# A change to a kernel

A Trainium2 kernel in raw Bass. Each change is traced through the code before it is run; then its result is given, and at the end why.

## The inputs

From the reference program:

~~~python
D_MODEL = 1024
BATCH = 1
SEQ = 512
DEPTH = 1
HEAD_DIM = 64
D_MIX = D_MODEL
D_MOBA = D_MIX // 2
D_RET = D_MIX - D_MOBA
N_HEADS_MOBA = D_MOBA // HEAD_DIM
N_HEADS_RET = D_RET // HEAD_DIM
N_PROJ = 3 * D_MOBA + 4 * D_RET
MOBA_BLOCK = 256
MOBA_TOPK = 3
Q_BLOCK = 128
RET_CHUNK = 256
REL_BUCKETS = 32
REL_MAX_DIST = 128
ROPE_BASE = 10000.0
D_FF = ((8 * D_MODEL // 3 + 255) // 256) * 256
CONV_WIDTH = 3
EPS = 1e-6
NEG = -1e30
kernel_name = 'hybrid_moba_retention_block'
_drawn_inputs = setup_inputs
def setup_inputs(seed: int = 0) -> dict:
    key = jax.random.key(seed)
    ks = jax.random.split(key, 12)
    L = DEPTH
    def nrm(k, shape, scale):
        return jax.random.normal(k, shape, jnp.float32) * scale
    return {
        'x': nrm(ks[0], (BATCH, SEQ, D_MODEL), 1.0),
        'norm_mix_pre': 1.0 + nrm(ks[1], (L, D_MODEL), 0.05),
        'w_in': nrm(ks[2], (L, D_MODEL, N_PROJ), D_MODEL ** -0.5),
        'rel_bias': nrm(ks[3], (REL_BUCKETS, N_HEADS_MOBA), 0.5),
        'w_out': nrm(ks[4], (L, D_MIX, D_MODEL), D_MIX ** -0.5),
        'norm_mix_post': 1.0 + nrm(ks[5], (L, D_MODEL), 0.05),
        'norm_ffn_pre': 1.0 + nrm(ks[6], (L, D_MODEL), 0.05),
        'w_up': nrm(ks[7], (L, D_MODEL, 2 * D_FF), D_MODEL ** -0.5),
        'conv_w': nrm(ks[8], (L, CONV_WIDTH, 2 * D_FF), CONV_WIDTH ** -0.5),
        'conv_b': nrm(ks[9], (L, 2 * D_FF), 0.02),
        'w_down': nrm(ks[10], (L, D_FF, D_MODEL), D_FF ** -0.5),
        'norm_ffn_post': 1.0 + nrm(ks[11], (L, D_MODEL), 0.05),
    }
def setup_inputs(seed=0):
    import zlib
    import numpy as np
    out = dict(_drawn_inputs(seed))
    spreads = {}
    factors = {'conv_b': 3.396}
    for name, (base, spread) in spreads.items():
        noise = np.random.default_rng([zlib.crc32(name.encode()), seed]).standard_normal(out[name].shape)
        drawn = base * np.exp(spread * noise) if base else spread * noise
        out[name] = __import__('jax').numpy.asarray(drawn.astype(out[name].dtype))
    for name, factor in factors.items():
        out[name] = (out[name] * factor).astype(out[name].dtype)
    return out
~~~

## The kernel

This version passes the check below. Parts that the changes do not touch are left out, as marked.

~~~python
import math
from contextlib import ExitStack
import concourse.bass as bass
import numpy as np
from concourse import mybir
F32 = mybir.dt.float32
F32R = mybir.dt.float32r
ALU = mybir.AluOpType
ACT = mybir.ActivationFunctionType
AX = mybir.AxisListType
P = 128
SEQ, D = 512, 1024
HD = 64
HEADS = 8
DMIX = HEADS * HD
PAIRS = HEADS // 2
DFF = 2816
FT = DFF // P
KT = D // P
ST = SEQ // P
EPS = 1e-6
# ... lines 22 to 24 left out
KA, QA, VA, KR, QR, VR, GR = range(7)
NU = 7
OUT0 = NU * PAIRS
UP0 = OUT0 + 2 * KT
DOWN0 = UP0 + 2 * FT
SWEEP = FT // 2
LAST_UNIT = DOWN0 + 2 * SWEEP
SLOTS = 4
def slot_of(n):
    if n < OUT0:
# ... lines 35 to 47 stand in the diff
    if POOL_FROM <= n < POOL_TO:
        return n + 1 - POOL_FROM
    return n + 1 if n < POOL_FROM else n + 1 - (POOL_TO - POOL_FROM)
def at_turn(f, n, i, per_turn):
    if isinstance(i, int):
        return f(n + i * per_turn)
    a, b = f(n + per_turn), f(n + 2 * per_turn)
    return (b - a) * i + (2 * a - b)
def window(dram, head, rows):
    return bass.AP(dram, head * VEC, [[1, P], [VEC, rows], [1, SEQ]])
def build(nc, x, norm_mix_pre, w_in, rel_bias, w_out, norm_mix_post, norm_ffn_pre, w_up,
          conv_w, conv_b, w_down, norm_ffn_post, rotary, decay, onehot, out):
    ctx = ExitStack()
    with ctx:
        def sb(name, shape, dt=F32):
            return ctx.enter_context(nc.sbuf_tensor(name, shape, dt))
        def sem(name):
            return ctx.enter_context(nc.semaphore(name))
# ... lines 66 to 71 left out
        ident = sb("ident", [P, P])
# ... lines 73 to 81 left out
        neghalf = sb("neghalf", [P, 8])
        sumsq = sb("sumsq", [P, 16])
        meansq = sb("meansq", [P, 16])
        rstd = sb("rstd", [P, 16])
        osum = sb("osum", [P, 2 * ST, 2])
        negmax = sb("negmax", [P, HEADS])
        rowsum = sb("rowsum", [P, HEADS])
        rowinv = sb("rowinv", [P, HEADS])
# ... lines 90 to 94 left out
        work = sb("work", [P, 11776])
        def part(at, n):
            return work[:, at:at + n]
# ... lines 98 to 103 stand in the diff
        gate = part(4608, 512)
        rotc, rots = part(5120, 512), part(5632, 512)
# ... lines 106 to 116 left out
        ojunk = part(6144, 512)
# ... lines 118 to 120 left out
        djunk = part(FT * SEQ, 512)
# ... lines 122 to 124 left out
        bank = [ctx.enter_context(nc.psum_tensor(f"bank{b}", [P, 512], F32)) for b in range(8)]
        UNIT_BANK = [0, 1, 0, 1, 0, 1, 7]
        S_BANK, T_BANK, YA_BANK, YR_BANK = (2, 3), (4, 5), 6, 7
        O_BANK = [(0, 1), (5, 6), (2, 3), (4, 7)]
        H_BANK = [(2, 3), (4, 5), (6, 7), (2, 3)] + O_BANK
        UP_BANK = [0, 1, 5, 6]
        DOWN_BANK = [(2, 3, 4, 7), (0, 1, 5, 6)]
        x_loaded = [sem(f"x_loaded{s}") for s in range(ST)]
        raw_loaded = [sem(f"raw_loaded{s}") for s in range(SLOTS)]
# ... lines 134 to 151 left out
        w_hi, w_lo, w_lo_pool, unit_done = sem("w_hi"), sem("w_lo"), sem("w_lo_pool"), sem("unit_done")
        def lo_sem(n):
            return w_lo_pool if POOL_FROM <= n < POOL_TO else w_lo
        evacuated = sem("evacuated")
        swapped, cos_done, sin_done, rotated = sem("swapped"), sem("cos_done"), sem("sin_done"), sem("rotated")
        gate_tanh, gate_sigmoid, gate_ready = sem("gate_tanh"), sem("gate_sigmoid"), sem("gate_ready")
        aq_double, rq_double = sem("aq_double"), sem("rq_double")
# ... lines 159 to 165 stand in the diff
        r_sum, r_neg, r_centered, r_sq = sem("r_sum"), sem("r_neg"), sem("r_centered"), sem("r_sq")
# ... lines 167 to 173 stand in the diff
        f_hi, f_lo = sem("f_hi"), sem("f_lo")
        down_rows, down_gained, down_added = sem("down_rows"), sem("down_gained"), sem("down_added")
# ... lines 176 to 179 left out
        w_down_v = w_down[0].rearrange("(k p) n -> p k n", p=P)
        bias_dram = nc.dram_tensor("bias_vectors", (HEADS, VEC), F32, kind="Internal")
        def width(t):
            return P * (t + 1)
# ... lines 184 to 188 left out
        def _(sp):
            def load_x(s):
                sp.dma_start(xs[:, s, :], x[0, s * P:(s + 1) * P, :]).then_inc(x_loaded[s], 16)
            def load(n, i, per_turn, source, k_major=True):
                c = slot_of(n)
                if not (isinstance(i, int) and freed_at(n + i * per_turn) == 0):
                    m = n if isinstance(i, int) else n + per_turn
                    last_unit = freed_at(m + (i * per_turn if isinstance(i, int) else 0)) - 1
                    sp.wait_ge(lo_sem(last_unit), at_turn(lambda k: lo_count(freed_at(k) - 1), n, i, per_turn))
                    if not isinstance(i, int):
                        sp.sem_inc(load_granted, 1)
                dst = raw[:, c, :]
                if k_major:
                    dst = dst.rearrange("p (k n) -> p k n", n=source.shape[-1])
                sp.dma_start(dst, source).then_inc(raw_loaded[c], 16)
            def load_turn(i, j0=0, j1=NU):
# ... lines 205 to 212 stand in the diff
            load_x(3)
            sp.wait_ge(const_set, 2)
            sp.dma_start(relb[0:BUCKETS, :], rel_bias).then_inc(relb_loaded, 16)
            sp.dma_start(oneh, onehot).then_inc(oneh_loaded, 16)
            sp.dma_start(convrows[:, 0:3, :], conv_w[0].rearrange("j (t p) -> t j p", p=P)).then_inc(taps_loaded, 16)
            sp.dma_start(convrows[:, 3, :], conv_b[0].rearrange("(t p) -> t p", p=P)).then_inc(cbias_loaded, 16)
            load_turn(0, 2, 4)
            sp.dma_start(rot[:], rotary).then_inc(rot_loaded, 16)
            sp.dma_start(gains[:, 1, :], norm_mix_post[0].partition_broadcast(P)).then_inc(gains1_loaded, 16)
            load_turn(0, 4, NU)
            with sp.Fori(1, PAIRS) as i:
                load_turn(i)
            for n in range(2 * KT):
                load(OUT0 + n, 0, 0, w_out_v[:, n % KT, :], k_major=False)
            with sp.Fori(0, SWEEP) as i:
                for j in range(4):
                    side, half = j % 2, j // 2
                    load(UP0 + j, i, 4, w_up_v[:, :, bass.ds(side * DFF + half * P + i * (2 * P), P)])
# ... lines 231 to 237 stand in the diff
            for s in range(ST):
                for half in range(2):
                    sp.wait_ge(down_added, 2 * s + half + 1)
                    sp.dma_start(out[0, s * P:(s + 1) * P, half * 512:half * 512 + 512],
                                 finished(s, half)).then_inc(out_stored, 16)
            sp.wait_ge(out_stored, 16 * 2 * ST)
        @block.gpsimd
        def _(pool):
            pool.memset(neghalf[:], -0.5).then_inc(const_set, 1)
# ... lines 247 to 249 left out
            pool.memset(ident[:], 0.0).then_inc(ident_set, 1)
            pool.wait_ge(ident_set, 1)
            pool.affine_select(out=ident[:], in_=ident[:], compare_op=ALU.not_equal, fill=1.0, base=0,
                               pattern=[[-1, P]], channel_multiplier=1).then_inc(ident_set, 1)
            pool.wait_ge(ident_set, 2)
            def row_rstd(t, src):
                nc.gpsimd.tensor_scalar(meansq[:, t:t + 1], src, 1.0 / D, EPS, ALU.mult, ALU.add).then_inc(ms_done, 1)
                pool.wait_ge(ms_done, t + 1)
# ... lines 258 to 269 stand in the diff
                pool.wait_ge(w_hi, n + 1)
                nc.gpsimd.tensor_tensor(ws[:, c, 1, :], raw[:, c, :], ws[:, c, 0, :].bitcast(F32),
                                        ALU.subtract).then_inc(w_lo_pool, 1)
            def x_rstd(s):
                pool.wait_ge(sq_done, s + 1)
                row_rstd(s, sumsq[:, s:s + 1])
            x_rstd(0)
            x_rstd(1)
            split_lo(0)
# ... lines 279 to 284 stand in the diff
            def group_rstd(k):
                pool.wait_ge(r_var, k + 1)
                nc.gpsimd.tensor_scalar(gms[:], gvar[:], 1.0 / HD, EPS, ALU.mult, ALU.add).then_inc(r_ms, 1)
                pool.wait_ge(r_ms, k + 1)
                nc.gpsimd.tensor_tensor(grstd[:], gms[:], neghalf[:], ALU.pow).then_inc(r_rstd, 1)
            def rotary_sum(i, side):
                pool.wait_ge(sin_done, 2 * i + side + 1)
                nc.gpsimd.tensor_tensor(rotc, rotc, rots, ALU.add).then_inc(rotated, 1)
            def double_keys(keys, hi, signal, i, last_lo):
                pool.wait_ge(hi, 2 * i + 1)
                pool.wait_ge(w_lo_pool, lo_count(last_lo))
                for h in range(2):
                    own, other = slice(HD * h, HD * h + HD), slice(HD * (1 - h), HD * (1 - h) + HD)
                    nc.gpsimd.tensor_copy(keys[other, h, :], keys[own, h, :]).then_inc(signal, 1)
                    pool.wait_ge(signal, 2 * i + h + 1)
            for i in range(PAIRS):
# ... lines 301 to 307 stand in the diff
                if i:
                    pool.wait_ge(r_decayed, 8 * i)
                pool.dma_start(dtab, window(decay.tensor, 2 * i, 2)).then_inc(dtab_loaded, 16)
                split_lo(NU * i + 5)
# ... lines 312 to 333 left out
        def _(pe):
# ... lines 335 to 337 left out
            def turn_rows(t):
                banks = H_BANK[t]
                pe.wait_ge(h_rows, t + 1)
                for half in range(2):
                    if t == 3:
                        pe.wait_ge(h_lo, 2)
                    for k in range(4):
                        c = (4 * half + k) * P
                        ins = nc.tensor.transpose(bank[banks[half]][:, k * P:(k + 1) * P],
                                                  hrow[:, t % 2, c:c + P], ident[:])
                    ins.then_inc(h_turned, 1)
            def column_unit(n, dst, m0, m1, part=slice(0, SEQ), finish=True):
                c = slot_of(n)
                for m in range(m0, m1):
                    k, p = divmod(m, 3)
                    cols = slice(k * P, (k + 1) * P)
                    ins = three(dst[:, part], ws[:, c, 0, cols], ws[:, c, 1, cols], hT[:, 0, k, part], hT[:, 1, k, part],
                                p, m == 0, m == 23)
                if m1 == 24 and finish:
                    ins.then_inc(unit_done, 1)
# ... lines 358 to 360 left out
            FRONT, BACK = slice(0, SEQ // 2), slice(SEQ // 2, SEQ)
# ... lines 362 to 378 left out
            def ret_values(k):
                pe.wait_ge(evacuated, 2 * k + 2)
                pe.wait_ge(a_probsT, 8 * k + 8)
                for t in range(ST):
                    ins = nc.tensor.transpose(bank[T_BANK[0]][:, t * P:(t + 1) * P], vR[:, t * P:(t + 1) * P], ident[:])
# ... lines 384 to 396 left out
            def ret_mix(k, u):
# ... lines 398 to 402 left out
                for mt in range(3 - nt, 4):
                    c = packed(mt) + nt * P - (SEQ - width(mt))
                    ins = nc.tensor.matmul(bank[YR_BANK][:, (2 * nt + h) * HD:(2 * nt + h + 1) * HD],
# ... lines 406 to 409 left out
            def ret_turn_out(k):
                pe.wait_ge(r_normed, 1 * k + 1)
                for t in range(ST):
                    ins = nc.tensor.transpose(bank[YR_BANK][:, t * P:(t + 1) * P],
                                              centered[:, t * P:(t + 1) * P], ident[:])
                ins.then_inc(r_turned, 1)
            def moba_values(i, first):
# ... lines 417 to 420 left out
                for t in range(ST):
                    ins = nc.tensor.transpose(bank[T_BANK[1]][:, t * P:(t + 1) * P], vA[:, t * P:(t + 1) * P], ident[:])
                ins.then_inc(vA_turned, 1)
            def moba_scores(i, u, first):
                h, qt = u // 4, u % 4
# ... lines 426 to 432 left out
                rows = slice(HD * h, HD * h + HD)
                dst, tile, wide = bank[S_BANK[u % 2]][:, 0:width(qt)], slice(qt * P, (qt + 1) * P), slice(SEQ - width(qt), SEQ)
                nc.tensor.matmul(dst, qsA[:, h, tile], ksA[:, h, wide], start=True, stop=False)
# ... lines 436 to 442 stand in the diff
                    pe.wait_ge(a_probsT, 8 * i + u - 1)
                for t in range(qt + 1):
# ... lines 445 to 459 stand in the diff
                    project(i, r // 3, 8 * (r % 3), 8 * (r % 3) + 8)
                    if not first:
# ... lines 462 to 467 left out
                for u in range(12):
# ... lines 469 to 476 left out
                        moba_mix(i, u - 3, first)
                    if u < 8:
# ... lines 479 to 484 stand in the diff
            warm(4)
            turn_rows(1)
            pe.wait_ge(h_lo, 4)
            pe.wait_ge(w_lo_pool, 1)
            column_unit(0, bank[0], 0, 24, FRONT, False)
            turn_rows(2)
# ... lines 491 to 495 left out
            for j in range(4):
                ins = nc.tensor.transpose(bank[4][:, j * 2 * FT:(j + 1) * 2 * FT], convrows[:, j, :],
                                          ident[0:2 * FT, 0:2 * FT])
            ins.then_inc(conv_turned, 1)
# ... lines 500 to 503 left out
            for b, lo, hi in ((5, 0, 512), (6, 512, VEC)):
                ins = nc.tensor.matmul(bank[b][0:HEADS, 0:hi - lo], relb[:], oneh[:, lo:hi], start=True, stop=True)
# ... lines 506 to 512 left out
            def out_rows(pass_, m0, m1):
                for m in range(m0, m1):
                    k, r = divmod(m, 12)
                    n = OUT0 + pass_ * KT + k
                    s, half, p = 2 * pass_ + r // 6, r // 3 % 2, r % 3
                    if r == 0:
                        pe.wait_ge(lo_sem(n), lo_count(n))
                        if pass_ == 0 and k < PAIRS:
                            pe.wait_ge(a_ylo, k + 1)
                        if pass_ == 0 and k >= PAIRS:
                            pe.wait_ge(r_ylo, k - PAIRS + 1)
                    rows = slice(s * P, (s + 1) * P)
                    c = slot_of(n)
                    ins = three(bank[O_BANK[s][half]][:], yT[:, 0, k, rows], yT[:, 1, k, rows],
                                ws[:, c, 0, half * 512:half * 512 + 512], ws[:, c, 1, half * 512:half * 512 + 512],
                                p, k == 0 and p == 0, k == KT - 1 and p == 2)
                    if r == 11:
                        ins.then_inc(unit_done, 1)
                    if r == 5 and k == KT - 1:
                        ins.then_inc(o_rows, 1)
# ... lines 533 to 535 left out
            for r in range(10):
                if r == 0:
                    ret_values(k)
                if r >= 2:
# ... lines 540 to 568 stand in the diff
            with pe.Fori(1, SWEEP) as i:
                for j in range(4):
                    pe.wait_ge(w_lo, 4 * i + lo_count(UP0 + j))
                    pe.wait_ge(tap0, 4 * i + (j - 3))
                    column_unit(UP0 + j, bank[UP_BANK[j]], 0, 24)
            def down_product(sweep, c, kk, s, start, stop):
                cols, rows = slice(kk * 512, kk * 512 + 512), slice(s * P, (s + 1) * P)
                for p in range(3):
                    ins = three(bank[DOWN_BANK[sweep][s]][:], yT[:, 0, 2 * c + kk, rows], yT[:, 1, 2 * c + kk, rows],
                                ws[:, c, 0, cols], ws[:, c, 1, cols], p, start and p == 0, stop and p == 2)
                return ins
            def down_unit(sweep, n0, q, i, start):
                pe.wait_ge(w_lo, 2 * i + lo_count(n0 + q))
                pe.wait_ge(f_lo, 4 * i + (2 * (n0 - DOWN0 + q) + 2))
                for kk in range(2):
                    for s in range(ST):
                        ins = down_product(sweep, slot_of(n0 + q), kk, s, start and kk == 0, False)
                ins.then_inc(unit_done, 1)
            for sweep in range(2):
                first = DOWN0 + sweep * SWEEP
# ... lines 589 to 595 stand in the diff
                    for q in range(2):
# ... lines 597 to 620 stand in the diff
            def h_evacuate(t):
                banks = H_BANK[t]
                s = t % ST
                for half in range(2):
                    act.wait_ge(h_turned, 2 * t + half + 1)
                    nc.scalar.activation(hT[:, 0, 4 * half:4 * half + 4, s * P:(s + 1) * P],
                                         bank[banks[half]][:].rearrange("p (k c) -> p k c", k=4),
                                         ACT.Copy).then_inc(h_hi, 1)
            def row_squares(t):
                if t:
                    act.wait_ge(sq_done, t)
                nc.scalar.activation(junk, xs[:, t % ST, :], ACT.Square, accum_out=sumsq[:, t:t + 1]).then_inc(sq_done, 1)
            def x_in(s):
                act.wait_ge(x_loaded[s], 16)
# ... lines 635 to 648 stand in the diff
            for b, lo, hi in ((5, 0, 512), (6, 512, VEC)):
                nc.scalar.activation(bvec[:, lo:hi], bank[b][0:HEADS, 0:hi - lo], ACT.Copy, scale=8.0).then_inc(bvec_ready, 1)
            def stack_hi(src, keys, queries, side, signal):
                for h in range(2):
                    own = slice(HD * h, HD * h + HD)
                    if side == 0:
                        ins = nc.scalar.activation(keys[own, h, ::-1], src[own, :], ACT.Copy)
                    else:
                        ins = nc.scalar.activation(queries[own, h, :], src[own, :], ACT.Copy)
                ins.then_inc(signal, 1)
            def evacuate(i, j, dst, first):
                act.wait_ge(unit_done, at_turn(lambda n: n + 1, j, i, NU))
                nc.scalar.activation(dst, bank[UNIT_BANK[j]][:], ACT.Copy).then_inc(evacuated, 1)
            def swap_halves(i, j, first):
                act.wait_ge(unit_done, at_turn(lambda n: n + 1, j, i, NU))
                if j == QR or not first:
                    act.wait_ge(rotated, 2 * i + (j - KR))
                for b in range(4):
                    src = 32 * (b ^ 1)
                    ins = nc.scalar.activation(rots[32 * b:32 * b + 32, :], bank[UNIT_BANK[j]][src:src + 32, :], ACT.Copy)
# ... lines 669 to 672 left out
            def moba_stack(i, side, first):
                act.wait_ge(unit_done, at_turn(lambda n: n + 1, KA + side, i, NU))
# ... lines 675 to 677 left out
            def ret_stack(i, side, first):
                act.wait_ge(rotated, 2 * i + side + 1)
# ... lines 680 to 682 left out
            def mixer_turn(i, first):
                for r in range(9):
# ... lines 685 to 688 left out
                                             ACT.Copy).then_inc(vR_ready, 1)
                    if r == 3:
# ... lines 691 to 697 stand in the diff
                        evacuate(i, VA, vA[:, ::-1], first)
                    if u == 1:
                        if not first:
                            act.wait_ge(a_pv, 8 * i)
                        act.wait_ge(vA_turned, 1 * i + 1)
                        nc.scalar.activation(vArow, bank[T_BANK[1]][:].rearrange("p (t c) -> p t c", t=ST),
                                             ACT.Copy).then_inc(vA_ready, 1)
                    if 2 <= u < 10:
                        v = u - 2
                        w = width(v % 4)
                        act.wait_ge(a_turned, 8 * i + v + 1)
                        if v >= 2:
                            act.wait_ge(a_pv, 8 * i + v - 1)
# ... lines 711 to 720 stand in the diff
                    if u == 3:
                        swap_halves(i, KR, first)
                    if u == 6:
                        swap_halves(i, QR, first)
# ... lines 725 to 732 left out
                        ret_stack(i, 0, first)
                    if u == 9:
# ... lines 735 to 741 stand in the diff
            mixer_turn(0, True)
            with act.Fori(1, PAIRS) as i:
# ... lines 744 to 751 left out
            nc.scalar.activation(squares, centered, ACT.Square).then_inc(r_sq, 1)
            split_hi(OUT0 + 8)
            act.wait_ge(r_gated, PAIRS)
            nc.scalar.activation(yT[:, 0, KT - 1, :], gated, ACT.Copy).then_inc(r_yhi, 1)
            split_hi(OUT0 + 9)
            def out_squares(s):
# ... lines 758 to 764 stand in the diff
                row_squares(ST + s)
            for k in range(KT):
                split_hi(OUT0 + KT + k + 2)
                if k == 0:
                    act.wait_ge(o_rows, 1)
                    out_squares(0)
                    act.wait_ge(unit_done, OUT0 + KT)
# ... lines 772 to 774 left out
                if k == 3:
                    x_squares(1)
                if k == 5:
                    h_evacuate(ST)
                if k == 7:
                    h_evacuate(ST + 1)
            act.wait_ge(o_rows, 2)
            out_squares(2)
# ... lines 783 to 791 stand in the diff
                t = 2 * i + ((FT if j % 2 else 0) + j // 2)
                dst = (cb if j % 2 else ca)[:, j // 2, :]
                act.wait_ge(unit_done, 4 * i + (UP0 + j + 1))
                if not first:
                    act.wait_ge(f_ready, 2 * i + (j // 2 - 1))
                def col(tap):
                    c = 2 * FT * tap + t
                    return conv[:, c:c + 1] if isinstance(c, int) else conv[:, bass.ds(c, 1)]
                nc.scalar.activation(dst, bank[UP_BANK[j]][:], ACT.Identity, scale=col(2), bias=col(3)).then_inc(tap2, 1)
                if j % 2:
                    act.wait_ge(tap0, 4 * i + j)
                    nc.scalar.activation(ca[:, j // 2, :], ca[:, j // 2, :], ACT.Gelu_apprx_tanh).then_inc(gelu_done, 1)
            def f_split_hi(n0, q, i):
                for kk in range(2):
                    k0 = 2 * ((n0 - DOWN0) % SWEEP + q) + kk
                    k = 4 * i + k0
                    src = fT[:, k, :] if isinstance(k, int) else fT[:, bass.ds(k, 1), :].rearrange("p o c -> p (o c)")
                    nc.scalar.activation(yT[:, 0, 2 * slot_of(n0 + q) + kk, :], src, ACT.Copy).then_inc(f_hi, 1)
            def down_squares(sweep):
# ... lines 811 to 822 stand in the diff
                if j >= 2:
                    split_hi(UP0 + 2 + j)
                up_post(0, j, True)
            with act.Fori(1, SWEEP - 1) as i:
                for j in range(4):
                    split_hi(UP0 + 2 + j, i, 4)
# ... lines 829 to 849 left out
        def _(dve):
            def f32(ap):
                return ap.bitcast(F32)
            def split_lo(n, i=0, per_turn=0):
                c = slot_of(n)
                dve.wait_ge(w_hi, at_turn(lambda m: m + 1, n, i, per_turn))
                nc.vector.tensor_tensor(ws[:, c, 1, :], raw[:, c, :], f32(ws[:, c, 0, :]), ALU.subtract).then_inc(w_lo, 1)
            def normed_rows(t):
                dve.wait_ge(rstd_done, t + 1)
                if t >= 2:
                    dve.wait_ge(h_turned, 2 * (t - 1))
                nc.vector.scalar_tensor_tensor(hrow[:, t % 2, :], xs[:, t % ST, :], rstd[:, t:t + 1],
                                               gains[:, 0, :], ALU.mult, ALU.mult).then_inc(h_rows, 1)
            def h_low(t):
                banks = H_BANK[t]
                s = t % ST
                for half in range(2):
                    dve.wait_ge(h_hi, 2 * t + half + 1)
                    cols = (slice(None), slice(4 * half, 4 * half + 4), slice(s * P, (s + 1) * P))
# ... lines 869 to 887 left out
            def stack_lo(src, keys, keys_lo, queries, side, signal):
                for h in range(2):
# ... lines 890 to 892 left out
                    else:
                        ins = nc.vector.tensor_tensor(queries[other, h, :], src[own, :], f32(queries[own, h, :]), ALU.subtract)
# ... lines 895 to 909 left out
            def grouped(ap):
                return ap.rearrange("p (g e) -> p g e", e=HD)
            def spread(ap):
                return ap.unsqueeze(2).to_broadcast([P, HEADS, HD])
# ... lines 914 to 921 left out
            def ret_variance(k):
                dve.wait_ge(r_sq, 1 * k + 1)
                nc.vector.tensor_reduce(gvar[:], grouped(squares), AX.X, ALU.add).then_inc(r_var, 1)
# ... lines 925 to 928 left out
            def ret_gate(k):
                dve.wait_ge(r_turned, 1 * k + 1)
                nc.vector.tensor_tensor(gated, bank[YR_BANK][:], gate, ALU.mult).then_inc(r_gated, 1)
# ... lines 932 to 938 left out
            def bias_and_max(i, u, first):
# ... lines 940 to 943 left out
                if u >= 3:
                    dve.wait_ge(a_turned, 8 * i + u - 2)
                if not first:
                    dve.sem_inc(bias_granted, 1)
# ... lines 948 to 963 stand in the diff
                for r in range(9):
# ... lines 965 to 969 left out
                        moba_stack(i, 0)
# ... lines 971 to 978 stand in the diff
                        if u == 1:
                            ret_center(i - 1)
                        if u == 3:
                            ret_variance(i - 1)
# ... lines 983 to 985 left out
                            ret_gate(i - 1)
# ... lines 987 to 999 stand in the diff
            with dve.Fori(1, PAIRS) as i:
# ... lines 1001 to 1003 left out
            for r in range(8):
                ret_decay(k, r)
                if r in (1, 3, 5, 6):
# ... lines 1007 to 1014 stand in the diff
            ret_low(k)
            split_lo(OUT0 + 9)
            def out_gain(s):
# ... lines 1018 to 1021 left out
                for half in range(2):
                    dve.wait_ge(o_sq, 2 * s + half + 1)
                    nc.vector.tensor_tensor(orow[:, s % 2, half * 512:half * 512 + 512], bank[O_BANK[s][half]][:],
                                            gains[:, 1, half * 512:half * 512 + 512], ALU.mult).then_inc(o_gained, 1)
            def out_residual(s):
                dve.wait_ge(o_rstd, s + 1)
                dve.wait_ge(o_gained, 2 * s + 2)
                for half in range(2):
                    cols = slice(half * 512, half * 512 + 512)
                    nc.vector.scalar_tensor_tensor(xs[:, s, cols], orow[:, s % 2, cols], rstd[:, 8 + s:9 + s],
                                                   xs[:, s, cols], ALU.mult, ALU.add).then_inc(x_added, 1)
            dve.wait_ge(gains2_loaded, 16)
            for k in range(KT):
# ... lines 1035 to 1043 left out
                if k == 4:
                    normed_rows(ST + 1)
# ... lines 1046 to 1049 left out
            out_gain(2)
            out_residual(2)
# ... lines 1052 to 1059 stand in the diff
            def up_post(i, j):
                t = 2 * i + ((FT if j % 2 else 0) + j // 2)
                c = (cb if j % 2 else ca)[:, j // 2, :]
                def col(tap):
                    a = 2 * FT * tap + t
                    return conv[:, a:a + 1] if isinstance(a, int) else conv[:, bass.ds(a, 1)]
                dve.wait_ge(tap2, 4 * i + (j + 1))
                nc.vector.scalar_tensor_tensor(c[:, 1:SEQ], bank[UP_BANK[j]][:, 0:SEQ - 1], col(1), c[:, 1:SEQ],
                                               ALU.mult, ALU.add).then_inc(tap1, 1)
                dve.wait_ge(tap1, 4 * i + (j + 1))
                nc.vector.scalar_tensor_tensor(c[:, 2:SEQ], bank[UP_BANK[j]][:, 0:SEQ - 2], col(0), c[:, 2:SEQ],
                                               ALU.mult, ALU.add).then_inc(tap0, 1)
# ... lines 1072 to 1078 left out
            def down_gain(half, s):
                dve.wait_ge(down_rows, ST * half + s + 1)
                if half == 0:
                    dve.wait_ge(o_sq, 2 * ST + s + 1)
                else:
                    dve.wait_ge(o_sq, 3 * ST + s + 1)
                nc.vector.tensor_tensor(finished(s, half), bank[DOWN_BANK[half][s]][:],
                                        gains[:, 1, half * 512:half * 512 + 512], ALU.mult).then_inc(down_gained, 1)
# ... lines 1087 to 1110 left out
            for sweep in range(2):
# ... lines 1112 to 1121 left out
                down_lo(first + SWEEP - 1, 0, 0)
            def down_residual(s):
                dve.wait_ge(o_rstd, ST + s + 1)
                dve.wait_ge(down_gained, ST + s + 1)
                for half in range(2):
# ... lines 1127 to 1136 stand in the diff
    ang = (np.arange(SEQ, dtype=np.float32)[None, :] * inv.astype(np.float32)[:, None]).astype(np.float64)
    cos = np.tile(np.cos(ang), (4, 1))
# ... lines 1139 to 1170 left out
~~~

## The check

Each version is built for the chip and then run in the instruction-level simulator with its race detector on. The run must end, and the outputs must be finite and agree with the reference within bounds. A version can fail by a data race, a semaphore race, a deadlock, NaN or inf, wrong values, a read of memory that it has not written, or a refusal by the build. The simulator fills memory that was never written with NaN and refuses most reads of bytes that still belong to an earlier tile.

## Change 1, to the kernel above

~~~diff
--- before.py
+++ after.py
@@ -35,13 +35,11 @@
         return n % NU % SLOTS
     if n < DOWN0:
         return (n - OUT0) % SLOTS
-    k = (n - DOWN0) % SWEEP
-    return 2 if k == SWEEP - 1 else k % 2
+    sweep, k = divmod(n - DOWN0, SWEEP)
+    return 2 if k == SWEEP - 1 else (0, 1, 3, 0)[2 * sweep + k % 2]
 def loads_of_slot(n):
     return sum(slot_of(m) == slot_of(n) for m in range(n + 1))
 def freed_at(n):
-    if n >= DOWN0 and (n - DOWN0) % SWEEP < SWEEP - 1:
-        return n - 1
     return max((m + 1 for m in range(n) if slot_of(m) == slot_of(n)), default=0)
 POOL_FROM, POOL_TO = 0, OUT0 + 2
 def lo_count(n):
@@ -98,6 +96,7 @@
         vA = part(0, 512)
         vArow = part(512, 512).rearrange("p (t c) -> p t c", t=ST)
         probs = part(1024, 1536).rearrange("p (r c) -> p r c", r=3)
+        attended = probs[:, 2, :]
         probsT = part(2560, 1024).rearrange("p (r c) -> p r c", r=2)
         vR = part(3584, 512)
         vRrow = part(4096, 512).rearrange("p (t c) -> p t c", t=ST)
@@ -159,7 +158,8 @@
         aq_hi, aq_lo, rq_hi, rq_lo = sem("aq_hi"), sem("aq_lo"), sem("rq_hi"), sem("rq_lo")
         vA_turned, vA_ready = sem("vA_turned"), sem("vA_ready")
         a_scores, a_biased, a_exp, a_inv = sem("a_scores"), sem("a_biased"), sem("a_exp"), sem("a_inv")
-        a_probs, a_turned, a_probsT, a_pv = sem("a_probs"), sem("a_turned"), sem("a_probsT"), sem("a_pv")
+        a_turned, a_probsT, a_pv = sem("a_turned"), sem("a_probsT"), sem("a_pv")
+        a_normed, a_out_turned = sem("a_normed"), sem("a_out_turned")
         a_yhi, a_ylo = sem("a_yhi"), sem("a_ylo")
         vR_turned, vR_ready = sem("vR_turned"), sem("vR_ready")
         r_scores, r_decayed, r_pv = sem("r_scores"), sem("r_decayed"), sem("r_pv")
@@ -167,7 +167,7 @@
         r_var, r_ms, r_rstd, r_normed = sem("r_var"), sem("r_ms"), sem("r_rstd"), sem("r_normed")
         r_turned, r_gated, r_yhi, r_ylo = sem("r_turned"), sem("r_gated"), sem("r_yhi"), sem("r_ylo")
         o_rows, o_gained = sem("o_rows"), sem("o_gained")
-        o_sq, o_sum, o_ms, o_rstd = sem("o_sq"), sem("o_sum"), sem("o_ms"), sem("o_rstd")
+        o_sq, o_ms, o_rstd = sem("o_sq"), sem("o_ms"), sem("o_rstd")
         x_added = sem("x_added")
         tap2, tap1, tap0 = sem("tap2"), sem("tap1"), sem("tap0")
         gelu_done, f_ready = sem("gelu_done"), sem("f_ready")
@@ -205,8 +205,8 @@
                 for j in range(j0, j1):
                     load(j, i, NU, w_in_v[:, :, bass.ds(GROUPS[j] * DMIX + i * P, P)])
             load_x(0)
+            load_x(1)
             sp.dma_start(gains[:, 0, :], norm_mix_pre[0].partition_broadcast(P)).then_inc(gains_loaded, 16)
-            load_x(1)
             load_turn(0, 0, 1)
             load_x(2)
             load_turn(0, 1, 2)
@@ -231,7 +231,9 @@
             for sweep in range(2):
                 cols = slice(sweep * 512, sweep * 512 + 512)
                 first = DOWN0 + sweep * SWEEP
-                with sp.Fori(0, SWEEP // 2) as i:
+                for q in range(2):
+                    load(first + q, 0, 2, w_down_v[:, 2 * q:2 * q + 2, cols])
+                with sp.Fori(1, SWEEP // 2) as i:
                     for q in range(2):
                         load(first + q, i, 2, w_down_v[:, bass.ds(2 * q + 4 * i, 2), cols])
                 load(first + SWEEP - 1, 0, 0, w_down_v[:, FT - 2:FT, cols])
@@ -258,12 +260,10 @@
                 nc.gpsimd.tensor_tensor(rstd[:, t:t + 1], meansq[:, t:t + 1], neghalf[:, 0:1], ALU.pow).then_inc(rstd_done, 1)
             def out_rstd(t):
                 pool.wait_ge(o_sq, 2 * t + 2 if t < ST else 2 * ST + ST + (t - ST) + 1)
-                nc.gpsimd.tensor_tensor(meansq[:, 8 + t:9 + t], osum[:, t, 0:1], osum[:, t, 1:2], ALU.add).then_inc(o_sum, 1)
-                pool.wait_ge(o_sum, t + 1)
-                nc.gpsimd.tensor_scalar(sumsq[:, 8 + t:9 + t], meansq[:, 8 + t:9 + t], 1.0 / D, EPS,
-                                        ALU.mult, ALU.add).then_inc(o_ms, 1)
+                nc.gpsimd.tensor_scalar(meansq[:, 8 + t:9 + t], osum[:, t, 0:1], osum[:, t, 1:2], EPS,
+                                        ALU.add, ALU.add).then_inc(o_ms, 1)
                 pool.wait_ge(o_ms, t + 1)
-                nc.gpsimd.tensor_tensor(rstd[:, 8 + t:9 + t], sumsq[:, 8 + t:9 + t], neghalf[:, 0:1],
+                nc.gpsimd.tensor_tensor(rstd[:, 8 + t:9 + t], meansq[:, 8 + t:9 + t], neghalf[:, 0:1],
                                         ALU.pow).then_inc(o_rstd, 1)
             def split_lo(n):
                 c = slot_of(n)
@@ -279,6 +279,7 @@
             x_rstd(2)
             split_lo(1)
             x_rstd(3)
+            split_lo(2)
             pool.wait_ge(bvec_ready, 2)
             pool.dma_start(bias_dram[:, :], bvec[:]).then_inc(bvec_stored, 16)
             pool.wait_ge(bvec_stored, 16)
@@ -301,7 +302,8 @@
                 if i:
                     pool.wait_ge(a_biased, 8 * i)
                 pool.dma_start(btab, window(bias_dram, 2 * i, 2)).then_inc(btab_loaded, 16)
-                split_lo(NU * i + 2)
+                if i:
+                    split_lo(NU * i + 2)
                 split_lo(NU * i + 3)
                 double_keys(ksA, aq_hi, aq_double, i, NU * i + 3)
                 split_lo(NU * i + 4)
@@ -436,7 +438,7 @@
                 nc.tensor.matmul(dst, qsA[rows, h, tile], klA[rows, wide], start=False, stop=True).then_inc(a_scores, 1)
             def moba_turn(i, u):
                 qt = u % 4
-                pe.wait_ge(a_probs, 8 * i + u + 1)
+                pe.wait_ge(a_exp, 8 * i + u + 1)
                 if u < 2:
                     pe.wait_ge(vA_ready, 1 * i + 1)
                 else:
@@ -445,15 +447,20 @@
                     ins = nc.tensor.transpose(bank[T_BANK[u % 2]][:, t * P:(t + 1) * P],
                                               probs[:, u % 3, t * P:(t + 1) * P], ident[:])
                 ins.then_inc(a_turned, 1)
+            def moba_turn_out(i):
+                pe.wait_ge(a_normed, 1 * i + 1)
+                for t in range(ST):
+                    ins = nc.tensor.transpose(bank[YA_BANK][:, t * P:(t + 1) * P], attended[:, t * P:(t + 1) * P], ident[:])
+                ins.then_inc(a_out_turned, 1)
             def moba_mix(i, u, first):
                 h, qt = u // 4, u % 4
                 if u == 0 and not first:
                     pe.wait_ge(a_ylo, 1 * i)
                 pe.wait_ge(a_probsT, 8 * i + u + 1)
                 for t in range(qt + 1):
-                    ins = nc.tensor.matmul(bank[YA_BANK][HD * h:HD * h + HD, qt * P:(qt + 1) * P],
-                                           vArow[:, 3 - qt + t, HD * h:HD * h + HD],
-                                           probsT[:, u % 2, t * P:(t + 1) * P], start=t == 0, stop=t == qt)
+                    ins = nc.tensor.matmul(bank[YA_BANK][:, (2 * qt + h) * HD:(2 * qt + h + 1) * HD],
+                                           probsT[:, u % 2, t * P:(t + 1) * P],
+                                           vArow[:, 3 - qt + t, HD * h:HD * h + HD], start=t == 0, stop=t == qt)
                 ins.then_inc(a_pv, 1)
             def mixer_turn(i, first):
                 for r in range(6 if first else 0, 9):
@@ -479,6 +486,7 @@
                         moba_scores(i, u, first)
                     if 2 <= u < 10:
                         moba_turn(i, u - 2)
+                moba_turn_out(i)
             pe.wait_ge(ident_set, 2)
             warm(12)
             turn_rows(0)
@@ -540,29 +548,33 @@
                     ret_mix(k, r - 2)
                 if r < 8:
                     ret_scores(k, r)
-                if r == 0:
+                if r == 1:
                     pe.wait_ge(a_ylo, PAIRS)
                 out_rows(0, 5 * r, 5 * r + 5)
-            out_rows(0, 50, 84)
+            out_rows(0, 50, 77)
             ret_turn_out(k)
-            out_rows(0, 84, 96)
+            out_rows(0, 77, 96)
             pe.wait_ge(r_gated, PAIRS)
             pe.wait_ge(r_decayed, 8 * PAIRS)
             pe.wait_ge(vR_ready, PAIRS)
-            for k in range(KT):
+            for k in range(KT - 2):
                 out_rows(1, 12 * k, 12 * k + 12)
                 if k == 4:
                     turn_rows(ST)
-                if k == 6:
-                    turn_rows(ST + 1)
+            a, b = 12 * (KT - 2), 12 * (KT - 1)
+            out_rows(1, a, a + 6)
+            turn_rows(ST + 1)
+            out_rows(1, b, b + 6)
+            out_rows(1, a + 6, a + 12)
+            out_rows(1, b + 6, b + 12)
             for j in range(4):
                 if j == 0:
                     pe.wait_ge(h_lo, 2 * ST + 4)
-                if j == 3:
-                    turn_rows(ST + 2)
                 pe.wait_ge(w_lo, lo_count(UP0 + j))
-                column_unit(UP0 + j, bank[UP_BANK[j]], 0, 24, FRONT, False)
-            turn_rows(ST + 3)
+                column_unit(UP0 + j, bank[UP_BANK[j]], 0, 12, FRONT)
+                if j >= 2:
+                    turn_rows(ST + j)
+                column_unit(UP0 + j, bank[UP_BANK[j]], 12, 24, FRONT, False)
             pe.wait_ge(h_lo, 4 * ST)
             for j in range(4):
                 column_unit(UP0 + j, bank[UP_BANK[j]], 0, 24, BACK)
@@ -589,7 +601,7 @@
                 if sweep == 0:
                     pe.wait_ge(h_lo, 4 * ST)
                 else:
-                    pe.wait_ge(tap0, 2 * 2 * FT // 2)
+                    pe.wait_ge(tap0, 2 * FT)
                 for q in range(2):
                     down_unit(sweep, first, q, 0, q == 0)
                 with pe.Fori(1, SWEEP // 2 - 1) as i:
@@ -597,24 +609,23 @@
                         down_unit(sweep, first, q, i, False)
                 down_unit(sweep, first, 0, SWEEP // 2 - 1, False)
                 n = first + SWEEP - 1
-                pe.wait_ge(w_lo, lo_count(n))
-                pe.wait_ge(f_lo, 2 * (n - DOWN0) + 2)
-                for s in range(ST):
+                for m, s in ((n - 1, 0), (n - 1, 1), (n, 0), (n, 1), (n - 1, 2), (n, 2), (n - 1, 3), (n, 3)):
+                    if s == 0:
+                        pe.wait_ge(w_lo, lo_count(m))
+                        pe.wait_ge(f_lo, 2 * (m - DOWN0) + 2)
                     for kk in range(2):
-                        ins = down_product(sweep, slot_of(n - 1), kk, s, False, False)
-                    if s == ST - 1:
+                        ins = down_product(sweep, slot_of(m), kk, s, False, m == n and kk == 1)
+                    if m == n:
+                        ins.then_inc(down_rows, 1)
+                    elif s == ST - 1:
                         ins.then_inc(unit_done, 1)
-                    for kk in range(2):
-                        ins = down_product(sweep, slot_of(n), kk, s, False, kk == 1)
-                    ins.then_inc(down_rows, 1)
                 pe.wait_ge(down_rows, ST * sweep + ST)
                 pe.sem_inc(unit_done, 1)
         @block.scalar
         def _(act):
             def split_hi(n, i=0, per_turn=0):
                 c = slot_of(n)
-                act.wait_ge(raw_loaded[c], at_turn(lambda m: 16 * loads_of_slot(m), n, i, per_turn)
-                            if n < DOWN0 else 16 * (i * 1) + 16 * loads_of_slot(n))
+                act.wait_ge(raw_loaded[c], at_turn(lambda m: 16 * loads_of_slot(m), n, i, per_turn))
                 if not (isinstance(i, int) and freed_at(n + i * per_turn) == 0):
                     act.wait_ge(unit_done, at_turn(freed_at, n, i, per_turn))
                 nc.scalar.activation(ws[:, c, 0, :], raw[:, c, :], ACT.Copy).then_inc(w_hi, 1)
@@ -635,14 +646,15 @@
                 row_squares(s)
             x_in(0)
             x_in(1)
+            split_hi(0)
             h_evacuate(0)
-            split_hi(0)
+            h_evacuate(1)
             x_in(2)
-            h_evacuate(1)
             split_hi(1)
             x_in(3)
             h_evacuate(2)
             h_evacuate(3)
+            split_hi(2)
             act.wait_ge(conv_turned, 1)
             nc.scalar.activation(conv[:], bank[4][:, 0:8 * FT], ACT.Copy).then_inc(conv_ready, 1)
             act.wait_ge(bvec_made, 1)
@@ -691,7 +703,7 @@
                         moba_stack(i, 0, first)
                     if r == 6:
                         moba_stack(i, 1, first)
-                    if r % 3 == 1:
+                    if r % 3 == 1 and not (r == 1 and first):
                         split_hi(r // 3 + 2, i, NU)
                 for u in range(12):
                     if u == 0:
@@ -711,10 +723,11 @@
                         nc.scalar.activation(probsT[:, v % 2, 0:w], bank[T_BANK[v % 2]][:, 0:w],
                                              ACT.Copy).then_inc(a_probsT, 1)
                     if u < 8:
-                        w = width(u % 4)
+                        w, g = width(u % 4), 2 * (u % 4) + u // 4
                         act.wait_ge(a_biased, 8 * i + u + 1)
                         nc.scalar.activation(probs[:, u % 3, 0:w], probs[:, u % 3, 0:w], ACT.Exp, scale=-1.0,
-                                             bias=negmax[:, u:u + 1], accum_out=rowsum[:, u:u + 1]).then_inc(a_exp, 1)
+                                             bias=negmax[:, u:u + 1],
+                                             accum_out=rowsum[:, g:g + 1]).then_inc(a_exp, 1)
                     if u == 2 and not first:
                         act.wait_ge(r_centered, 1 * i)
                         nc.scalar.activation(squares, centered, ACT.Square).then_inc(r_sq, 1)
@@ -735,7 +748,7 @@
                         ret_stack(i, 1, first)
                     if u % 3 == 1:
                         split_hi(u // 3 + 5, i, NU)
-                act.wait_ge(a_pv, 8 * i + 8)
+                act.wait_ge(a_out_turned, 1 * i + 1)
                 nc.scalar.activation(yT[:, 0, i, :] if isinstance(i, int)
                                      else yT[:, 0, bass.ds(i, 1), :].rearrange("p o c -> p (o c)"),
                                      bank[YA_BANK][:], ACT.Copy).then_inc(a_yhi, 1)
@@ -758,7 +771,7 @@
                 for half in range(2):
                     if s or half:
                         act.wait_ge(o_sq, 2 * s + half)
-                    nc.scalar.activation(ojunk, bank[O_BANK[s][half]][:], ACT.Square,
+                    nc.scalar.activation(ojunk, bank[O_BANK[s][half]][:], ACT.Square, scale=D ** -0.5,
                                          accum_out=osum[:, s, half:half + 1]).then_inc(o_sq, 1)
             def x_squares(s):
                 act.wait_ge(x_added, 2 * s + 2)
@@ -783,9 +796,9 @@
             split_hi(UP0 + 2)
             act.wait_ge(unit_done, UP0)
             out_squares(3)
+            x_squares(2)
             split_hi(UP0 + 3)
-            for s in (2, 3):
-                x_squares(s)
+            x_squares(3)
             for s in (2, 3):
                 h_evacuate(ST + s)
             def up_post(i, j, first):
@@ -811,12 +824,12 @@
                 for s in range(ST):
                     act.wait_ge(down_rows, ST * sweep + s + 1)
                     act.wait_ge(o_sq, 2 * ST + ST * sweep + s)
-                    nc.scalar.activation(djunk, bank[DOWN_BANK[sweep][s]][:], ACT.Square,
+                    nc.scalar.activation(djunk, bank[DOWN_BANK[sweep][s]][:], ACT.Square, scale=D ** -0.5,
                                          accum_out=osum[:, ST + s, sweep:sweep + 1]).then_inc(o_sq, 1)
             def down_hi(n0, q, i):
                 c = slot_of(n0 + q)
                 act.wait_ge(raw_loaded[c], 16 * i + 16 * loads_of_slot(n0 + q))
-                act.wait_ge(unit_done, 2 * i + freed_at(n0 + q))
+                act.wait_ge(unit_done, at_turn(freed_at, n0 + q, i, 2))
                 nc.scalar.activation(ws[:, c, 0, :], raw[:, c, :], ACT.Copy).then_inc(w_hi, 1)
                 f_split_hi(n0, q, i)
             for j in range(4):
@@ -948,16 +961,18 @@
                 nc.vector.tensor_tensor_reduce(out=probs[:, u % 3, 0:w], in0=bank[S_BANK[u % 2]][:, 0:w],
                                                in1=btab[:, h, 0:w], scale=-0.125, scalar=3.0e38, op0=ALU.add,
                                                op1=ALU.min, accum_out=negmax[:, u:u + 1]).then_inc(a_biased, 1)
-            def normalise(i, u):
-                w = width(u % 4)
-                dve.wait_ge(a_exp, 8 * i + u + 1)
-                nc.vector.reciprocal(rowinv[:, u:u + 1], rowsum[:, u:u + 1]).then_inc(a_inv, 1)
-                dve.wait_ge(a_inv, 8 * i + u + 1)
-                nc.vector.tensor_scalar(probs[:, u % 3, 0:w], probs[:, u % 3, 0:w], rowinv[:, u:u + 1], None,
-                                        ALU.mult).then_inc(a_probs, 1)
-            def rotate(i, j):
+            def normalise(i):
+                dve.wait_ge(a_exp, 8 * i + 8)
+                nc.vector.reciprocal(rowinv[:], rowsum[:]).then_inc(a_inv, 1)
+                dve.wait_ge(a_inv, 1 * i + 1)
+                dve.wait_ge(a_pv, 8 * i + 8)
+                nc.vector.tensor_tensor(grouped(attended), grouped(bank[YA_BANK][:]), spread(rowinv[:]),
+                                        ALU.mult).then_inc(a_normed, 1)
+            def rotate(i, j, first):
                 side = j - KR
                 dve.wait_ge(swapped, 2 * i + side + 1)
+                if side or not first:
+                    dve.wait_ge(rq_lo, 2 * i + side)
                 nc.vector.tensor_tensor(rotc, bank[UNIT_BANK[j]][:], rot[:, 0, :], ALU.mult).then_inc(cos_done, 1)
                 nc.vector.tensor_tensor(rots, rots, rot[:, 1, :], ALU.mult).then_inc(sin_done, 1)
             def mixer_turn(i, first):
@@ -971,8 +986,6 @@
                     if r == 6:
                         moba_stack(i, 1)
                 for u in range(12):
-                    if 1 <= u < 9:
-                        normalise(i, u - 1)
                     if u < 8:
                         bias_and_max(i, u, first)
                     if not first:
@@ -987,13 +1000,14 @@
                         if u == 7:
                             ret_low(i - 1)
                     if u == 4:
-                        rotate(i, KR)
+                        rotate(i, KR, first)
                     if u == 6:
                         ret_stack(i, 0)
                     if u == 7:
-                        rotate(i, QR)
+                        rotate(i, QR, first)
                     if u == 9:
                         ret_stack(i, 1)
+                normalise(i)
                 dve.wait_ge(a_yhi, 1 * i + 1)
                 nc.vector.tensor_tensor(y_slice(1, i), bank[YA_BANK][:], f32(y_slice(0, i)), ALU.subtract).then_inc(a_ylo, 1)
             mixer_turn(0, True)
@@ -1007,8 +1021,8 @@
                     split_lo(OUT0 + 2 + (1, 3, 5, 6).index(r))
             split_lo(OUT0 + 6)
             ret_center(k)
+            ret_variance(k)
             split_lo(OUT0 + 7)
-            ret_variance(k)
             ret_norm(k)
             split_lo(OUT0 + 8)
             ret_gate(k)
@@ -1052,8 +1066,8 @@
             split_lo(UP0 + 2)
             out_gain(3)
             out_residual(3)
+            normed_rows(ST + 2)
             split_lo(UP0 + 3)
-            normed_rows(ST + 2)
             normed_rows(ST + 3)
             h_low(ST + 2)
             h_low(ST + 3)
@@ -1127,10 +1141,8 @@
                     nc.vector.scalar_tensor_tensor(finished(s, half), finished(s, half), rstd[:, 12 + s:13 + s],
                                                    xs[:, s, half * 512:half * 512 + 512],
                                                    ALU.mult, ALU.add).then_inc(down_added, 1)
-            down_gain(1, 0)
             for s in range(ST):
-                if s + 1 < ST:
-                    down_gain(1, s + 1)
+                down_gain(1, s)
                 down_residual(s)
 def rotary_table():
     inv = np.float32(10000.0) ** (-np.arange(0, HD, 2, dtype=np.float32) / np.float32(HD))
~~~

### Trace

1. Hunks in order.
- `slot_of`/`freed_at`: down units use slots 0,1 (sweep 0) and 3,0 (sweep 1), the last unit slot 2; the special case of `freed_at` goes.
- `attended` is `probs[:, 2, :]`; `a_probs` and `o_sum` go; `a_normed` and `a_out_turned` come.
- SP: `load_x(1)` before gains; first two down loads of each sweep peeled.
- Pool: `out_rstd` fused; `split_lo(2)` hoisted.
- PE: `moba_turn` waits `a_exp`; `moba_mix` output turned round; `moba_turn_out` added; the `a_ylo` wait goes from r=0 to r=1; out and up order; down tail.
- ACT: `at_turn` counts, prologue order, rowsum column `g`, `a_out_turned`, `scale=D ** -0.5`, x_squares order.
- DVE: one `normalise` per turn, `rq_lo` waits in `rotate`, reorderings, tail.

2. Slots. SWEEP=11, UP0=OUT0+16, 44 up units, so UP0+40..43 hold slots 0..3. `freed_at`: sweep 0 k=0 gives UP0+41, k=1 UP0+42, k=2..9 n-1, k=10 UP0+43. Sweep 1: k=0 (slot 3) gives UP0+44=DOWN0, k=1 (slot 0, last held by sweep 0 k=8) DOWN0+9, k=2..9 n-1, k=10 DOWN0+11. The peeled loads take the irregular values as ints. In `sp.Fori(1, 5)`, `at_turn` uses k=2 and k=4 (q=0) or k=3 and k=5 (q=1), both n-1, so it is linear: the middle trip i=3, q=0 gives k=6, waiting the lo split of k=4. The raw bytes are therefore split before overwrite.

3. ACT's loop over `down_hi` is left out. If its i starts at 0 in a loop, extrapolation gives n-1: DOWN0+10 for sweep 1 k=0 against a need of DOWN0, and DOWN0+11 for k=1 against DOWN0+9; both are later than needed and reached once sweep 0 ends. With an int i the value is exact. `raw_loaded` at `16 * i + 16 * loads_of_slot(n0 + q)` rises by one load per i in slots 0, 1 and 3 alike. yT index `2 * slot + kk` reaches 7, inside KT=8. Where `finished` lives is not printed; whether it meets slot 3 cannot be read here.

4. Does `attended` overwrite probabilities still needed? u=2 and u=5 use slot 2. `normalise` waits `a_pv` 8i+8, so every mix, and every transpose before it, has ended. The next writer of slot 2 is `bias_and_max` at u=2 of the next turn on DVE, which first passed `dve.wait_ge(a_yhi, 1 * i + 1)`; ACT signals that after `a_out_turned`. Closed.

5. Layout. `moba_mix` has lhsT probsT [keys,128 queries] and rhs vArow [keys,64], giving [128,64] in columns `(2 * qt + h) * HD`. Exp puts its sum in g = 2*(u%4)+u//4, the same group (u=5: qt=1, h=1, g=3, columns 192..255). `spread(rowinv[:])` scales group g. `moba_turn_out` transposes tile t: rows h*64+d, columns queries of t, as yT had before. Dividing after the product is the same algebra, with exponentials already bounded by the max.

6. Bank 6. Each start=True group finishes before the next begins, and the Trainium skill's PSUM page says clearing removes bits, not data, so earlier columns survive. DVE reads after `a_pv`; PE writes transposes after `a_normed`; ACT after `a_out_turned`; DVE's low part after `a_yhi`; the next mix after `a_ylo`. No two engines overlap in the bank.

7. Rowsum, negmax and rowinv next turn: ACT's first exp comes after its `a_out_turned` wait, which follows `a_normed`, hence the reciprocal. DVE's negmax writes follow `a_exp` 8i+8. rowinv is rewritten only after `a_yhi`, beyond the multiply.

8. The removed per-u normalise carried DVE waits on its own `a_inv`. What relied on them? `rotate` overwrites rotc after `stack_lo` read it; the new `dve.wait_ge(rq_lo, 2 * i + side)` covers that. QR at i=0 waits 1, met by `ret_stack(0, 0)` at u=6, before u=7; KR at i=1 waits 2, met at u=9 of turn 0. This takes one increment per stack; the increment line of `stack_lo` is left out.

9. The `a_ylo` wait at r=1. r=0 now runs m=0..4, writing only banks 0 and 1 (m=0..2, m=3..4). Bank 1 held VR: `ret_values` waits `evacuated` 2k+2 first. Bank 0 held QR, read by swap and rotate; `ret_scores(k, 0)` comes earlier and consumes the rotated queries, though its wait lines are left out. m=0 itself waits `a_ylo` 1 for yT. Bank 5 starts at m=6 and bank 6 at m=9, both after the wait for PAIRS.

10. Out pass tail. `ret_turn_out` at m=77 is k=6, r=5, before `r_ylo` PAIRS is demanded at m=84; no cycle with `r_gated`. DVE's `ret_variance` before `split_lo(OUT0+7)` needs ACT's squares; ACT's next `split_hi(OUT0+8)` needs unit OUT0+4, done at m=59. Pass 1: 72..77, turn, 84..89 (`o_rows` becomes 2), 78..83, 90..95; unit_done rises for k=6 then k=7, in order. Banks 2,3 finish before 4,7; `turn_rows(ST + 1)` uses 5,6, freed by pass 0.

11. Up start. DVE goes residual(3), normed_rows(6), split_lo(UP0+3), normed_rows(7). ACT goes out_squares(3), x_squares(2), split_hi(UP0+3), x_squares(3). normed_rows(6) needs sq of row 6, which needs residual(2), already past; split_lo(UP0+3) needs ACT's next step. PE at j=2 turns row 6 with `h_rows` 7, then j=3 waits split_lo(UP0+3), then row 7. No circle. m1=12 does not increment unit_done.

12. Prologue. ACT split_hi order 0,1,2, then 3 at r=4 since r=1 is skipped when first; Pool's split_lo 0,1,2 and `if i:` agree. ACT's `h_evacuate(1)` before `x_in(2)` needs only rows 0 and 1. Pool's split_lo(0) needs w_hi 1, issued before.

13. Pool's fused `tensor_scalar`: both operands are [P,1] fp32 SBUF; (s0 + s1) + EPS, the squares scaled by 1/1024 through D^-0.5 before squaring. It writes meansq 8..15, clear of `row_rstd`'s 0..7.

14. Down tail: waits at s=0 for both units; each bank's stop comes with (n, s), down_rows increments in s order, unit_done for n-1 at s=3, before the final `sem_inc`. `2 * FT`=44 equals the old value. The last DVE loop gains then adds per s; Pool's rstd follows ACT squares, which do not wait on it.

15. No fault found. The riskiest new access is `attended` over probs slot 2 with bank 6 reused, closed by `dve.wait_ge(a_pv, 8 * i + 8)` and the `a_out_turned`/`a_yhi` chain. Remaining doubt lies in unprinted DVE self-ordering and in `finished`. The forecast is a pass.

Verdict before the run: it passes the check (chance of passing: 79 in 100).

### Result

The version passed the check.

## Why change 1 passed

A near version failed with a data race:

~~~text
RaceCondition: Single-core race (core 0)
WRITE(work) without proper synchronization with prior op READ(work) which is DVE instruction #33, but this WRITE is only synchronized with DVE instructions through #32.
Prior Instruction I-3237 : DVE TensorTensor wait:S[rq_hi]>=1 out=[dt.float32r@klR_set+511:[[512, 64], [-1, 512]]] in=[dt.float32@work_set+5120:[[11776, 64], [1, 512]], dt.float32@ksR_set+511:[[1024, 64], [-1, 512]]] op=AluOpType.subtract 
[cut]
~~~

From that version to this one:

~~~diff
--- before.py
+++ after.py
@@ -969,7 +969,9 @@
                 nc.vector.tensor_tensor(grouped(attended), grouped(bank[YA_BANK][:]), spread(rowinv[:]),
                                         ALU.mult).then_inc(a_normed, 1)
-            def rotate(i, j):
+            def rotate(i, j, first):
                 side = j - KR
                 dve.wait_ge(swapped, 2 * i + side + 1)
+                if side or not first:
+                    dve.wait_ge(rq_lo, 2 * i + side)
                 nc.vector.tensor_tensor(rotc, bank[UNIT_BANK[j]][:], rot[:, 0, :], ALU.mult).then_inc(cos_done, 1)
                 nc.vector.tensor_tensor(rots, rots, rot[:, 1, :], ALU.mult).then_inc(sin_done, 1)
@@ -999,9 +1001,9 @@
                             ret_low(i - 1)
                     if u == 4:
-                        rotate(i, KR)
+                        rotate(i, KR, first)
                     if u == 6:
                         ret_stack(i, 0)
                     if u == 7:
-                        rotate(i, QR)
+                        rotate(i, QR, first)
                     if u == 9:
                         ret_stack(i, 1)
~~~

The change could most easily have broken at the `rotc` buffer. In turn 0 DVE runs `ret_stack(i, 0)` at u=6, whose `stack_lo` reads `rotc`. At u=7 `rotate(i, QR, first)` writes `rotc` again. In the kernel before the change `normalise(i, u - 1)` stood between them: its `dve.wait_ge(a_inv, 8 * i + u + 1)` awaited a reciprocal issued after that read on the same in-order queue. The change removes that wait. What replaces it is `dve.wait_ge(rq_lo, 2 * i + side)`: side 1, i=0 gives 1, which the u=6 stack supplies.

The near version differs only there: `rotate(i, j)` had no such wait. Its message names the prior read, DVE #33, a TensorTensor with `wait:S[rq_hi]>=1` reading `work_set+5120`, which is where `rotc` begins. It says the write is ordered only through #32. The write is not named in the printed part, but the repair adds a wait only in `rotate`, and the first `rotate` after that read is the QR one of turn 0.

The deciding rule is read from the message together with the repair: the detector wants a wait or an explicit drain between a DVE instruction's read and a later DVE instruction's overwrite, even though both are on one engine. The Trainium skill's VectorE page warns about same-engine read-after-write; for this write-after-read it states no measurement. The chip was not run.

The trace in hindsight. The forecast was right. Step 8 decided it: it asked what leaned on the removed `a_inv` waits, found the `rotc` overwrite and closed it with the `rq_lo` line, values 1 and 2 recounting correctly. Step 15 ranked `attended` as riskiest, while the near failure was on `rotc`. For KR at i=1 the new `normalise` wait on `a_inv` already orders the earlier stack. Steps 3, 8 and 9 rested partly on left-out lines: the ACT down loop and `finished`, the `stack_lo` increment, and the waits of `ret_scores`. The pass settles these doubts for the simulator only.

To carry over. When a per-step operation is removed from a DVE loop, look for waits on its own semaphore that also ordered neighbouring DVE reads before overwrites, and find the line that now orders each pair.
